# A change to a kernel

A Trainium2 kernel in raw Bass. Each change is traced through the code before it is run; then its result is given, and at the end why.

## The inputs

From the reference program:

~~~python
D_MODEL = 1024
BATCH = 1
SEQ = 512
DEPTH = 1
DEC_BATCH = 1
DEC_SEQ = 32
PAST_LEN = 256
CHUNK = 64
D_CONV = D_MODEL // 2
CONV_A_W = 3
D_SSD = D_MODEL // 2
SSD_HEAD_DIM = 64
SSD_HEADS = D_SSD // SSD_HEAD_DIM
SSD_GROUPS = 2
SSD_HPG = SSD_HEADS // SSD_GROUPS
SSD_STATE = 128
SSD_CONV_W = 4
XBC_DIM = D_SSD + 2 * SSD_GROUPS * SSD_STATE
IN_SIZES = (D_CONV, D_CONV, D_CONV, D_SSD, XBC_DIM, SSD_HEADS)
IN_DIM = sum(IN_SIZES)
D_MIX = D_CONV + D_SSD
N_MEM = 256
MEM_HEADS = 4
MEM_HEAD_DIM = D_MODEL // MEM_HEADS
D_ATT = MEM_HEADS * MEM_HEAD_DIM
PEER_HEADS = 8
N_KEYS = 128
N_EXPERTS = N_KEYS * N_KEYS
PEER_TOPK = 16
PEER_DK = 256
PEER_DK_HALF = PEER_DK // 2
PEER_BLOCK = 128
EPS = 1e-6
kernel_name = "hybrid_stream_conv_ssd_peer_step"
~~~

The reference program's inputs, by name, type and shape:

~~~text
x_prompt: float32 [1, 512, 1024]
x_sample: float32 [1, 32, 1024]
mem_prompt: float32 [1, 256, 1024]
cache_conv_a: float32 [1, 1, 2, 512]
cache_conv_ssd: float32 [1, 1, 3, 1024]
state_ssd: float32 [1, 1, 8, 64, 128]
cache_mem_k: float32 [1, 1, 256, 4, 256]
cache_mem_v: float32 [1, 1, 256, 4, 256]
ln_mix_w: float32 [1, 1024]
w_in: float32 [1, 1024, 3080]
conv_a_w: float32 [1, 3, 512]
conv_s_w: float32 [1, 4, 1024]
conv_s_b: float32 [1, 1024]
dt_bias: float32 [1, 8]
a_log: float32 [1, 8]
d_skip: float32 [1, 8]
ssd_norm_w: float32 [1, 512]
w_out: float32 [1, 1024, 1024]
ln_mem_w: float32 [1, 1024]
mem_norm_w: float32 [1, 1024]
w_mq: float32 [1, 1024, 1024]
w_mk: float32 [1, 1024, 1024]
w_mv: float32 [1, 1024, 1024]
w_mo: float32 [1, 1024, 1024]
ln_ffn_w: float32 [1, 1024]
w_pq: float32 [1, 1024, 2048]
sub_keys: float32 [1, 8, 2, 128, 128]
u_tab: float32 [1, 16384, 1024]
v_tab: float32 [1, 16384, 1024]
final_norm_w: float32 [1024]
~~~

## The kernel

This version passes the check below. Parts that the changes do not touch are left out, as marked.

~~~python
from contextlib import ExitStack
import numpy as np
import concourse.bass as bass
from concourse import mybir
ALU = mybir.AluOpType
ACT = mybir.ActivationFunctionType
AXX = mybir.AxisListType.X
F32 = mybir.dt.float32
U32 = mybir.dt.uint32
P = 128
D = 1024
DC = D // P
# ... lines 13 to 18 left out
PH, NK, TOPK = 8, 128, 16
# ... lines 20 to 27 left out
OH_TOK = 4
CH_TOK = 16
# ... lines 30 to 40 left out
DENSE = [1, 2]
# ... lines 42 to 45 left out
def pos(t):
    return ORDER.index(t)
def dense(g):
# ... lines 49 to 55 left out
    for b in ("gc", "v", "gb", "x0"):
        s += [("in", g, b, m) for m in range(4)]
        if g == 0 and b in ("gc", "v"):
            s += [("memn", "gc v".split().index(b))]
# ... lines 60 to 87 left out
    s += [("keep_x", DENSE[g])]
# ... lines 89 to 99 left out
PE_US = {"const": 1.0, "turn": 1.3, "memn": 1.6, "in": 4.2, "q": 4.2, "pq": 4.2, "z": 3.8, "o": 3.8, "mo": 3.8, "kv": 3.8, "s1": 4, "s2": 6,
         "s3": 8, "s4": 3, "a1": 7, "a2": 6, "sc": 0.9, "kt": 0.6, "sk": 0.6, "dt": 3, "tt": 0.4, "gb": 1.2}
DVE_US = {"turn": 1.4, "memn": 2.4, "in": 0.3, "ca": 2.1, "cs": 2.2, "dt": 3.5, "s1": 2.6, "s2": 2.4, "s3": 4.8, "s4": 1.4, "o": 0.45, "mo": 0.45,
          "a1": 3.8, "norm": 1.2, "keep": 0.3, "rt": 1.9, "smd": 0.8, "tt": 0.6, "oh": 1.9, "final": 1.3, "add": 22.0}
# ... lines 104 to 111 left out
        return 0.0
    return DVE_US.get(x[0], 0.0)
def rt(t, h):
    return [("rt", t, h, k) for k in range(4)]
def soft(t):
    return [("sme", t), ("smd", t)]
def merged(a, b):
    s, na, nb = [], 0, 0
    while na < len(a) or nb < len(b):
        if nb == len(b) or na < len(a) and nb * len(a) >= na * len(b):
            s.append(a[na])
            na += 1
        else:
            s.append(b[nb])
            nb += 1
    return s
def batches(t):
    s = []
    for k in range(0, P // OH_TOK, 2):
        s += [("oh", t, k), ("oh", t, k + 1), ("gb", t, k), ("gb", t, k + 1)]
    return s
def plan():
    work = dense(0)
    lead = work.index(("sc", 0, 0)) + 1
    out, work = work[:lead], work[lead:] + dense(1)
    slots = []
    for i in range(GSTEPS):
        for k in range(TOPK):
            slots += [("g", i, k)]
            slots += [("leave", 0)] * (i == PH + 1 and k == 1) + [("leave", 3)] * (i == 2 * PH + 1 and k == 1)
            slots += [("final", 0)] * (i == 2 * PH and k == 1) + [("final", 3)] * (i == 2 * PH + 1 and k == 8)
        slots += [("ge", i)]
    slots += [("add", GSTEPS - 1)]
    early, mid = 3 * (TOPK + 1), EARLY_SLOTS
    first = [x for h in range(PH) for x in rt(0, h)] + soft(0)
    second = [x for h in range(PH) for x in rt(1, h)] + soft(1)
    extra = first[:4] + merged(first[4:], slots[:TOPK + 1]) + merged(second, slots[TOPK + 1:early])
    extra += [("tt", 1)] + merged(batches(1), slots[early:mid])
    slots = slots[mid:]
    t_pe = t_dve = 0.0
    gone, held, late, odd = set(out), [], [], 0
    for w in work:
        if w[0] in LONG:
            out += held
            t_pe += sum(PE_US["gb"] for x in held if x[0] == "gb")
            held = []
        while (extra or late) and w[0] in LONG and t_dve < t_pe:
            odd += 1
            if late and (odd % 2 or not extra):
                out.append(late.pop(0))
                t_dve += dve_us(out[-1])
                continue
            if not extra:
                break
            x = extra[0]
            if x[0] == "rt" and ("sc", x[1], x[2] // 2) not in gone:
                break
            if x[0] == "oh" and held:
                break
            extra.pop(0)
            if x[0] in ("gb", "tt"):
                held.append(x)
                if x[0] == "tt":
                    break
                continue
            out.append(x)
            t_dve += dve_us(x)
        out.append(w)
        gone.add(w)
        t_pe += PE_US.get(w[0], 0.0)
        t_dve = max(t_dve, t_pe - 10) + dve_us(w)
        if w[0] == "sc" and w[1] == NP and w[2] < 3:
# ... lines 184 to 195 stand in the diff
    cut = slots.index(("g", PH - 1, 0))
    extra = routes[:4] + merged(routes[4:], slots[:cut]) + slots[cut:]
    total, used, nlk = sum(dve_us(x) for x in extra), 0.0, HRING
    out += [("w", b) for b in range(3)]
    for b in range(NBLK):
        if b + 3 < NBLK:
            out.append(("w", b + 3))
        while extra and used < total * (b + 1) / (NBLK - 3):
            x = extra.pop(0)
            out.append(x)
            used += dve_us(x)
        out.append(("vd", b))
        if nlk < NBLK:
            out.append(("lk", nlk))
            nlk += 1
    assert nlk == NBLK
    out += extra + [("fold",), ("leave", NP), ("final", NP)]
    for t in DENSE:
# ... lines 214 to 219 stand in the diff
        return [("sm", "D"), ("hi", "D")]
    if k == "turn":
        return [(("xt", seg[1], seg[2], q), "A" if seg[1] == 2 else "D") for q in range(2)]
    if k == "memn":
        return [(("mt", seg[1], q), "D") for q in range(2)]
    if k == "in":
        _, g, b, m = seg
        return [(seg, "D" if b == "v" or (g == 0 and b[0] == "x" and m % 2) else "A")]
    if k in ("z", "kv", "q", "sk", "pq", "ho"):
        return [(seg, "A")]
    if k == "kt":
# ... lines 231 to 237 stand in the diff
    if k == "s1":
        return [(("tx", seg[1]), "A"), (("tb", seg[1]), "A"), (("ac", seg[1]), "D"), (("cb", seg[1]), "D")]
    if k == "s2":
        return [(("ab", seg[1], 0), "A"), (("ab", seg[1], 1), "A")]
    if k == "s3":
        return [(("yo", seg[1]), "D"), (("yd", seg[1]), "D"), (("st", seg[1]), "D")]
    if k == "s4":
        return [(("yt", seg[1]), "D")]
    if k == "a1":
        return [(("s", seg[1], hp), "A") for hp in range(2)]
    if k == "a2":
        return [(("pt", seg[1], q), "A") for q in range(2)] + [(("ot", seg[1], q), "A") for q in range(2)]
    return []
JOBS = [j for seg in PLAN for j in jobs_of(seg)]
SEQN = {k: n for n, (k, _) in enumerate(JOBS)}
OWNER = dict(JOBS)
ORD = {}
for _own in "AD":
    for _i, _k in enumerate(k for k, o in JOBS if o == _own):
        ORD[_k] = _i
ROOTS = [s for s in PLAN if s[0] in ("norm", "memn", "s4", "leave")]
SCALED = [s for s in ROOTS if s[0] != "leave"]
ROUTED = {s[1:3]: n for n, s in enumerate(x for x in PLAN if x[0] == "rt" and x[3] == 3)}
SOFTS = [s[1] for s in PLAN if s[0] == "sme"]
def routed_up_to(t):
    return max(n for (u, _), n in ROUTED.items() if u == t) + 1
BLOCKS = []
for _g in range(2):
    _l = TG[_g][-1]
    BLOCKS += [("w_in", c + BW * h, ("in", _g, b, 2 * h + 1))
               for b, c in (("gc", 512), ("v", 1024), ("gb", 0), ("x0", 2048), ("x1", 2560)) for h in range(2)]
    BLOCKS += [("w_in", 1536 + BW * q, ("z", _g, q, _l)) for q in range(2)]
    if _g == 0:
        BLOCKS += [(w, BW * q, ("kv", kv, q, 1)) for kv, w in enumerate(("w_mk", "w_mv")) for q in range(4)]
    BLOCKS += [("w_out", BW * q, ("o", _g, q, _l)) for q in range(4)]
    BLOCKS += [("w_mq", BW * q, ("q", _g, 2 * q + 1)) for q in range(4)]
    BLOCKS += [("w_mo", BW * q, ("mo", _g, q, _l)) for q in range(4)]
    BLOCKS += [("w_pq", BW * q, ("pq", _g, 2 * q + 1)) for q in range(8)]
BLOCK_AT = {b: i for i, b in enumerate((w, c, k[1] if k[0] != "kv" else 0) for w, c, k in BLOCKS)}
TOPK_LINKS = 21
def block_at(seg):
    return max([s[1] for s in PLAN[:PLAN.index(seg)] if s[0] == "vd"])
FINALS = [s[1] for s in PLAN if s[0] == "final"]
GAIN_FREE, Y0_READY = block_at(("rt", 3, 3, 3)), block_at(("final", 0))
def step_tile(i):
    return 0 if i < PH else 3 if i < 2 * PH else NP
def step_head(i):
    return i % PH
def step_of(t, h):
    return {0: 0, 3: PH, NP: 2 * PH}[t] + h
def build_program(nc, a, o):
    ctx = ExitStack()
    with ctx:
        def sb(name, shape, dt=F32):
            return ctx.enter_context(nc.sbuf_tensor(name, shape, dt))
        def sem(name):
            return ctx.enter_context(nc.semaphore(name))
        X = sb("X", [P, NT, D])
        XN = sb("XN", [P, NT, D])
        ident = sb("ident", [P, P])
        stk = sb("stk", [P, SAM])
        EPSC = sb("EPSC", [P, 1])
        iota = sb("iota", [P, P])
        GAIN = sb("GAIN", [P, D])
        VB = sb("VB", [P, 3 * HS])
        IDX = sb("IDX", [P, GSTEPS * TOPK], U32)
        EA = sb("EA", [P, HS])
        SS = sb("SS", [P, 32])
        RS = sb("RS", [P, 32])
        MX = sb("MX", [P, 2 * MH])
        PSM = sb("PSM", [P, 4 * MH])
        HST = sb("HST", [P, 2, 512])
        EARLY = sb("EARLY", [P, 1024])
        M = sb("M", [P, 33224])
        PT_ = sb("PEER", [P, 5960])
        PSB = ctx.enter_context(nc.psum_tensor("PSB", [P, 8, 512], F32))
# ... lines 314 to 326 left out
        RING, SCO, ARO = 6144, 14336, 18432
# ... lines 328 to 334 left out
        STG = cut(M, SCO, 2, P, CH_TOK)
# ... lines 336 to 400 left out
        OHF = take_(2 * OH_TOK * 2 * P)
        OH = [cut(OHF, k * OH_TOK * 2 * P, OH_TOK, 2, P) for k in range(2)]
# ... lines 403 to 427 left out
        xd_done, oh_step, oh_done, oh_used, g_out, closed = map(sem, "xd_done oh_step oh_done oh_used g_out closed".split())
# ... lines 429 to 431 left out
        def loc(t, gap=0):
            s0 = TG[group(t)].index(t) * P
# ... lines 434 to 440 left out
        def wait_job(eng, key):
            eng.wait_ge(pe_done, SEQN[key] + 1)
        def wait_drained(eng, key):
            eng.wait_ge(ev[OWNER[key]], ORD[key] + 1)
        def bank_of(key):
            return PSB[:, SEQN[key] % NB, :]
# ... lines 447 to 450 left out
        def softs_before(t):
            return SOFTS.index(t)
# ... lines 453 to 468 left out
        def _(sp):
# ... lines 470 to 538 left out
            def leave(t):
                sp.wait_ge(y_norm, FINALS.index(t) + 1)
                dst = yp[t] if t < NP else o["y_sample"].rearrange("b p d -> (b p) d")
                sp.dma_start(dst, X[0:rows(t), t, :]).then_inc(y_out, 16)
            sp.wait_ge(xs_done, SCALED.index(("norm", 2, NP)) + 1)
# ... lines 544 to 558 left out
            for seg in PLAN:
                if seg[0] == "lk" and seg[1] + SR < NBLK:
# ... lines 561 to 563 left out
                if seg == ("gb", DENSE[1], P // OH_TOK - 1):
# ... lines 565 to 630 left out
        def _(pe):
# ... lines 632 to 658 left out
            def turn(ph, t):
                pe.wait_ge(xs_done, SCALED.index(("norm", ph, t)) + 1)
# ... lines 661 to 668 left out
            def memn(t):
                pe.wait_ge(xs_done, SCALED.index(("memn", t)) + 1)
                for q in range(2):
                    transposes(("mt", t, q), [MEM[:, t, (4 * q + c) * P:(4 * q + c + 1) * P] for c in range(4)])
            def in_(g, b, m):
                if b == "gc" and m == 0:
                    wait_drained(pe, ("xt", 0, TG[g][-1], 1))
                col = {"gc": 512, "v": 1024, "gb": 0, "x0": 2048, "x1": 2560}[b]
# ... lines 677 to 701 left out
            def s1(t):
# ... lines 703 to 706 left out
                cs, lt = loc(t, 3), TG[g].index(t)
# ... lines 708 to 729 left out
            def s3(t):
# ... lines 731 to 734 left out
                elif t == 0:
# ... lines 736 to 755 left out
            def s4(t):
                pe.wait_ge(xs_done, SCALED.index(("s4", t)) + 1)
# ... lines 758 to 777 left out
                for hp in range(2):
                    b = open_job(("s", t, hp))
                    for h in range(2):
                        for j in range(2):
                            c = 2 * (2 * hp + h) + j
                            last = pe.matmul(b[0:n, h * NMEM:(h + 1) * NMEM], QTg[g][:, c, loc(t)], kt_[:, c, :],
                                             start=(j == 0), stop=(j == 1))
                    done(last)
            def a2(t):
                g, n, st = group(t), rows(t), int(t == NP)
                v = V0 if g == 0 else VV[:, st]
                pe.wait_ge(p_done, pos(t) + 1)
                for q in range(2):
                    transposes(("pt", t, q), [PR[0:n, 2 * q + h, mc * P:(mc + 1) * P] for h in range(2) for mc in range(2)])
                wait_drained(pe, ("pt", t, 1))
                if g == 0:
                    wait_drained(pe, ("kv", 1, 3, 1))
                else:
                    pe.wait_ge(vv_in, 32)
                for q in range(2):
                    b = open_job(("ot", t, q))
                    for c in range(4):
                        h = (4 * q + c) // 2
                        for mc in range(2):
                            last = pe.matmul(b[:, c * P:c * P + n], v[:, mc, (4 * q + c) * P:(4 * q + c + 1) * P],
                                             PT[:, 2 * h + mc, 0:n], start=(mc == 0), stop=(mc == 1))
                    done(last)
            def mo(g, q, t):
                if q == 0:
                    wait_drained(pe, ("ot", t, 1))
                token_major(("mo", g, q, t), use_block("w_mo", BW * q, g), rows(t), lambda c: QTg[g][:, c, loc(t)])
            def sk(g, q):
                pe.wait_ge(sk_in, 16 * (g + 1))
                transposes(("sk", g, q), [SK[:, 4 * q + j, :] for j in range(4)])
            def pq(g, m):
                if m == 0:
                    wait_drained(pe, ("xt", 2, TG[g][-1], 1))
                feature_major(("pq", g, m), use_block("w_pq", BW * (m // 2), g), m % 2, XTg[g], NG[g])
            def sc(t, b4):
                g, n = group(t), rows(t)
                if b4 == 0:
                    wait_drained(pe, ("sk", g, 3))
                wait_drained(pe, ("pq", g, 4 * b4 + 3))
                b = open_job(("sc", t, b4))
                for j in range(4):
                    last = pe.matmul(b[0:n, j * P:(j + 1) * P], QPg[g][:, 4 * b4 + j, loc(t)], SKT[:, 4 * b4 + j, :],
                                     start=True, stop=True)
                done(last)
            nbank = [0]
            def small_bank():
                n = nbank[0]
                nbank[0] += 1
                if n >= 2:
                    pe.wait_ge(g_out, n - 1)
                return PSB[:, 6 + n % 2, :]
            settled = []
            def settle():
                if not settled:
                    for key, _ in JOBS[-NB:]:
                        wait_drained(pe, key)
                    settled.append(True)
            def tt(t):
                wait_routed(pe, t)
                pe.wait_ge(gates_done, softs_before(t) + 1)
                parts = [I12[:, t - 1, 0, :], I12[:, t - 1, 1, :], GATE[:, t, :, :].rearrange("p h k -> p (h k)")]
                if t == 1:
                    transposes(("tt", 1), parts)
                    return
                settle()
                pe.wait_ge(g_out, nbank[0])
                for k in range(3):
                    last = pe.transpose(PSB[:, 7, k * P:(k + 1) * P], parts[k], ident[:, :])
# ... lines 850 to 866 stand in the diff
            def lk(b):
                settle()
                if b == 0:
                    pe.wait_ge(xd_done, 2)
                if b >= 2:
                    pe.wait_ge(h_done, b - 1)
                pe.wait_ge(ublk_in[b % SR], 16 * (b // SR + 1))
                for c in range(DC):
                    last = pe.matmul(PSB[:, 4 + b % 2, 0:2 * P], UBLK[:, b % SR, c, :], XN[:, 1:3, c * P:(c + 1) * P], start=(c == 0), stop=(c == DC - 1))
                last.then_inc(lk_done, 1)
            def vd(b):
                pe.wait_ge(vblk_in[b % SR], 16 * (b // SR + 1))
                pe.wait_ge(wr_done, b + 1)
                for t in range(2):
                    for hf in range(2):
                        last = pe.matmul(PSB[:, 2 * t + hf, :], WR[:, b % WRING, t * P:(t + 1) * P],
                                         VBLK[:, b % SR, hf * 512:(hf + 1) * 512], start=(b == 0), stop=(b == NBLK - 1))
                last.then_inc(vd_done, 1)
            def fold():
                pe.wait_ge(v_added, GSTEPS * TOPK)
                pe.wait_ge(g_out, nbank[0])
                for hf in range(2):
                    last = pe.matmul(PSB[0:SAM, 6 + hf, :], stk[:, :], ACC[:, hf * 512:(hf + 1) * 512], start=True, stop=True)
                last.then_inc(fold_done, 1)
            does = {"const": const, "turn": turn, "memn": memn, "in": in_, "dt": dt, "z": z, "oc": oc, "kv": kv, "kt": kt,
                    "s1": s1, "s2": s2, "s3": s3, "s4": s4, "ho": ho, "o": o_, "q": q_, "a1": a1, "a2": a2, "mo": mo,
                    "sk": sk, "pq": pq, "sc": sc, "lk": lk, "tt": tt, "gb": gb, "vd": vd, "fold": fold}
            for seg in PLAN:
                if seg[0] in does:
                    does[seg[0]](*seg[1:])
        @block.scalar
        def _(act):
            def begin(key):
                wait_job(act, key)
                return bank_of(key)
            def drained(ins):
                ins.then_inc(ev["A"], 1)
            nstep = [0]
            def link(ins):
                nstep[0] += 1
                ins.then_inc(act_step, 1)
                act.wait_ge(act_step, nstep[0])
            def root_mean_square(key, junk, x, n, width):
                col = ROOTS.index(key)
                link(act.activation(junk, x, ACT.Square, scale=width ** -0.5, accum_out=SS[0:n, col:col + 1]))
                act.activation(SS[0:n, col:col + 1], SS[0:n, col:col + 1], ACT.Sqrt, bias=EPSC[0:n, :]).then_inc(root_done, 1)
            def norm(ph, t):
                n, g = rows(t), group(t)
                if ph == 0:
                    act.wait_ge(x_in[t], 16)
                else:
                    wait_drained(act, (("o", "mo")[ph - 1], g, 3, t))
                root_mean_square(("norm", ph, t), XN[0:n, t, :], X[0:n, t, :], n, D)
            def turn(ph, t):
                n, g = rows(t), group(t)
                if ph == 2:
                    for q in range(2):
                        b = begin(("xt", 2, t, q)).rearrange("p (c m) -> p c m", c=4)
                        drained(act.copy(XTg[g][:, 4 * q:4 * q + 4, loc(t)], b[:, :, 0:n]))
            def memn(t):
                act.wait_ge(mem_in, 16)
                wait_job(act, "hi")
                root_mean_square(("memn", t), K0[:, 1, :], MEM[:, t, :], P, D)
            def in_(g, b, m):
                if OWNER[("in", g, b, m)] == "D":
                    return
                dst, base, hist = {"gc": (U, 0, 2), "gb": (GB, 0, 0), "x0": (XB, 0, 3), "x1": (XB, 4, 3)}[b]
                ps = begin(("in", g, b, m))
                for s_, d_ in segs(g, hist):
                    last = act.copy(dst[:, base + m, d_], ps[:, s_])
                drained(last)
            def dt(g):
# ... lines 939 to 950 left out
            def z(g, q, t):
                b = begin(("z", g, q, t))
                drained(act.activation(ZS[0:rows(t), TG[g].index(t), q * BW:(q + 1) * BW], b[0:rows(t), 0:BW], ACT.Silu))
            def kv(k, q, mt):
                b = begin(("kv", k, q, mt))
                drained(act.copy((K0, V0)[k][:, mt, q * BW:(q + 1) * BW], b[:, 0:BW]))
            def s1(t):
# ... lines 958 to 961 left out
                drained(act.copy(XTK[0:n], b[0:n, :].rearrange("p (h q) -> p h q", h=HS)))
                b = begin(("tb", t))
                drained(act.copy(BT[0:n, :], b[0:n, 0:256]))
            def s2(t):
                n = rows(t)
                wait_drained(act, ("ac", t))
                for k in range(2):
                    b = begin(("ab", t, k)).rearrange("p (h l) -> p h l", h=4)
                    act.copy(E3[:, HS + 4 * k:HS + 4 * k + 4], b[:, :, n - 1])
# ... lines 971 to 980 left out
                act.wait_ge(y_done, pos(t) + 1)
                root_mean_square(("s4", t), T1[0:n], Y[0:n], n, DSSD)
            def ho(k):
                if k == 0:
                    act.wait_ge(ya_done, 8)
                drained(act.copy(HO[:, k, :], begin(("ho", k))))
            def kt(g, st, q):
                if g == 1:
                    b = begin(("kt", g, st, q)).rearrange("p (c m) -> p c m", c=2)
                    drained(act.copy(KTB[:, st, 2 * q:2 * q + 2, :], b))
            def q_(g, m):
                if g == 1 and m == 0:
                    wait_job(act, ("kt", 1, 1, 3))
                drained(act.copy(QTg[g][:, m, :], begin(("q", g, m))[:, 0:NG[g]]))
            def keep_x(t):
                g = group(t)
                for u in TG[g]:
                    wait_drained(act, ("xt", 2, u, 1))
                act.copy(XN[:, t, :].rearrange("p (c n) -> p c n", c=DC), XTg[g][:, :, loc(t)]).then_inc(xd_done, 1)
            def a1(t):
                n, o4 = rows(t), (pos(t) % 2) * MH
                if t != TG[group(t)][0]:
                    wait_job(act, ("pt", ORDER[pos(t) - 1], 1))
                for hp in range(2):
                    act.wait_ge(mx_done, 2 * pos(t) + hp + 1)
                    b = begin(("s", t, hp))
                    for h in range(2):
                        hh = 2 * hp + h
                        last = act.activation(PR[0:n, hh, :], b[0:n, h * NMEM:(h + 1) * NMEM], ACT.Exp,
                                              bias=MX[0:n, o4 + hh:o4 + hh + 1], scale=MD ** -0.5,
                                              accum_out=PSM[0:n, o4 + hh:o4 + hh + 1])
                    drained(last)
            def a2(t):
                g, n = group(t), rows(t)
                for q in range(2):
                    b = begin(("pt", t, q)).rearrange("p (c m) -> p c m", c=4)
                    drained(act.copy(PT[:, 4 * q:4 * q + 4, 0:n], b[:, :, 0:n]))
                for q in range(2):
                    b = begin(("ot", t, q)).rearrange("p (c m) -> p c m", c=4)
                    drained(act.copy(QTg[g][:, 4 * q:4 * q + 4, loc(t)], b[:, :, 0:n]))
            def sk(g, q):
                b = begin(("sk", g, q))
                drained(act.copy(SKT[:, 4 * q:4 * q + 4, :], b.rearrange("p (c m) -> p c m", c=4)))
            def pq(g, m):
                drained(act.copy(QPg[g][:, m, :], begin(("pq", g, m))[:, 0:NG[g]]))
            def sc(t, b4):
                if (t, b4) == (3, 0):
                    act.wait_ge(xs_done, SCALED.index(("norm", 2, NP)) + 1)
                if (t, b4) == (3, 2):
                    act.wait_ge(outs, 16 * 8)
                b = begin(("sc", t, b4))
                drained(act.copy(score_at(t, b4), b[0:rows(t), :]))
            def soft_exp(t):
                act.wait_ge(lg_done, routed_up_to(t))
                gate = GATES[:, :, :] if t == NP else GATE[:, t, :, :]
                act.activation(gate, gate, ACT.Exp).then_inc(exps_done, 1)
            def gelu(i):
                par = i % 2
                act.wait_ge(u_used, (i + 1) * TOPK)
                act.activation(GH[:, par, :], HID[:, par, :], ACT.Gelu).then_inc(gelu_done, 1)
            def lk(b):
                if b == 0:
                    wait_job(act, ("pq", 1, 15))
                    act.wait_ge(xd_done, 2)
                act.wait_ge(lk_done, b + 1)
                if b >= HRING:
                    act.wait_ge(wr_done, b - HRING + 1)
                act.activation(HR[:, b % HRING, :], PSB[:, 4 + b % 2, 0:2 * P], ACT.Gelu).then_inc(h_done, 1)
            def gb(t, n):
                tok = DENSE.index(t) * P + OH_TOK * n
                c, at = tok // CH_TOK, tok % CH_TOK
                if at == 0 and c < 2:
# ... lines 1053 to 1073 stand in the diff
                if t in DENSE:
                    act.wait_ge(closed, DENSE.index(t) + 2)
                elif t < NP:
                    act.wait_ge(v_added, (step_of(t, PH - 1) + 1) * TOPK)
                else:
                    act.wait_ge(closed, 1)
                root_mean_square(("leave", t), XN[0:n, t, :], X[0:n, t, :], n, D)
            act.wait_ge(const_ok, 1)
            does = {"norm": norm, "turn": turn, "memn": memn, "in": in_, "dt": dt, "cs": cs, "z": z, "kv": kv, "s1": s1, "s2": s2, "s4": s4,
                    "ho": ho, "kt": kt, "q": q_, "a1": a1, "a2": a2, "sk": sk, "pq": pq, "sc": sc,
                    "keep_x": keep_x, "sme": soft_exp, "ge": gelu, "lk": lk, "gb": gb, "leave": leave}
            for seg in PLAN:
                if seg[0] in does:
                    does[seg[0]](*seg[1:])
        @block.vector
        def _(dve):
            def begin(key):
                wait_job(dve, key)
                return bank_of(key)
            def drained(ins):
                ins.then_inc(ev["D"], 1)
            nstep = [0]
            def link(ins):
                nstep[0] += 1
                ins.then_inc(dve_step, 1)
                dve.wait_ge(dve_step, nstep[0])
            def inv_rms(key, n):
                col = ROOTS.index(key)
                dve.wait_ge(root_done, col + 1)
                link(dve.reciprocal(RS[0:n, col:col + 1], SS[0:n, col:col + 1]))
                return RS[0:n, col:col + 1]
            def scaled_drain(key, dst, col, n):
                b = begin(key).rearrange("p (c m) -> p c m", c=4)[:, :, 0:n]
                drained(dve.tensor_tensor(dst, b, bc(SMT[:, col:col + 4].unsqueeze(2), [P, 4, n]), ALU.mult))
            def const():
                b = begin("sm")
                drained(dve.tensor_copy(SMT[:, :], b[:, 0:SM_ROWS]))
                dve.wait_ge(ev["D"], 1)
                b = begin("hi")
                drained(dve.tensor_copy(HST[:, 1, :], b))
                dve.memset(HST[:, 0, :], 0.0).then_inc(hst_done, 1)
            def norm(ph, t):
                n, g = rows(t), group(t)
                rs = inv_rms(("norm", ph, t), n)
                if ph == 2:
                    dve.wait_ge(gain_in, 16)
                    dve.scalar_tensor_tensor(out=XN[0:n, t, :], in0=X[0:n, t, :], scalar=rs, in1=GAIN[0:n, :],
                                             op0=ALU.mult, op1=ALU.mult).then_inc(xs_done, 1)
                    return
                dve.tensor_scalar(XN[0:n, t, :], X[0:n, t, :], rs, None, ALU.mult).then_inc(xs_done, 1)
            def turn(ph, t):
                n, g = rows(t), group(t)
                if (ph, t) == (0, TG[1][0]):
                    dve.wait_ge(xd_done, 1)
                for q in range(2 * (ph < 2)):
                    scaled_drain(("xt", ph, t, q), XTg[g][:, 4 * q:4 * q + 4, loc(t)], (SM_MIX, SM_LMEM)[ph] + 4 * q, n)
            def memn(t):
                rs = inv_rms(("memn", t), P)
                dve.tensor_scalar(MEM[:, t, :], MEM[:, t, :], rs, None, ALU.mult).then_inc(xs_done, 1)
                for q in range(2):
                    scaled_drain(("mt", t, q), MT[:, 4 * q:4 * q + 4, t * P:(t + 1) * P], SM_MEMN + 4 * q, P)
            def in_(g, b, m):
                if b == "gc" and m == 0:
                    dve.wait_ge(const_ok, 2)
                    if g == 1:
                        dve.wait_ge(kept, 3)
                        wait_job(dve, ("sc", 1, 3))
                    dve.tensor_copy(U[:, :, 0:2], HU[:, :, :])
                    last = dve.tensor_copy(XB[:, :, 0:3], HX[:, :, :])
                    if g == 1:
                        dve.tensor_copy(U[:, :, 258:260], SMT[:, SM_HA:SM_HA + 8].rearrange("p (k c) -> p c k", k=2))
                        dve.tensor_copy(XB[:, :, 259:262], SMT[:, SM_HS:SM_HS + 24].rearrange("p (k c) -> p c k", k=3))
# ... lines 1146 to 1178 left out
            def ca(g, c):
                if c == 0:
                    wait_block(g, "gb")
# ... lines 1182 to 1241 left out
            def s1(t):
                n, g = rows(t), group(t)
                lt = TG[g].index(t)
# ... lines 1245 to 1265 left out
            def s3(t):
                n, g, st = rows(t), group(t), int(t == NP)
                lt = TG[g].index(t)
# ... lines 1269 to 1305 left out
            def routing(t, hd):
# ... lines 1307 to 1346 left out
                def experts():
# ... lines 1348 to 1353 left out
                    if t in DENSE:
# ... lines 1355 to 1360 left out
                    if t in DENSE:
                        dve.sem_inc(topk_done, 1)
                    else:
                        at = step_of(t, hd) * TOPK
                        dve.scalar_tensor_tensor(out=IDX[:, at:at + TOPK], in0=EQS[:, 0, :], scalar=float(NK),
# ... lines 1366 to 1369 left out
            def route(t, h, k):
                if k == 0:
                    pieces[(t, h)] = routing(t, h)
                pieces[(t, h)][k]()
            def soft_sum(t):
                gate = GATES[:, :, :] if t == NP else GATE[:, t, :, :]
                n, heads = softs_before(t), 2 if t == NP else PH
                dve.wait_ge(exps_done, n + 1)
                dve.tensor_reduce(GS[:, 0, 0:heads], gate, AXX, ALU.add).then_inc(gates_step, 1)
                dve.wait_ge(gates_step, 2 * n + 1)
                dve.reciprocal(GS[:, 1, 0:heads], GS[:, 0, 0:heads]).then_inc(gates_step, 1)
                dve.wait_ge(gates_step, 2 * n + 2)
                dve.tensor_tensor(gate, gate, bc(GS[:, 1, 0:heads].unsqueeze(2), [P, heads, TOPK]), ALU.mult).then_inc(gates_done, 1)
            def dot(i, s):
                t, par = step_tile(i), i % 2
                ring_in(dve, ua_in, i, s)
                if t == NP and s == 0:
                    dve.wait_ge(relaid_x, 48)
                u = UA[:, s % RR, :]
                dve.tensor_tensor_reduce(u, u, XN[:, t, :], 1.0, 0.0, ALU.mult, ALU.add, HID[:, par, s:s + 1]).then_inc(u_used, 1)
            def weigh(i):
                t, par = step_tile(i), i % 2
                dve.wait_ge(gates_done, softs_before(t) + 1)
                dve.wait_ge(gelu_done, i + 1)
                gate = GATES[:, step_head(i), :] if t == NP else GATE[:, t, step_head(i), :]
                dve.tensor_tensor(WT[:, par, :], gate, GH[:, par, :], ALU.mult).then_inc(w_done, 1)
            def add(i, s):
                t, par, n = step_tile(i), i % 2, i * TOPK + s
                ring_in(dve, va_in, i, s)
                if s == 0:
                    dve.wait_ge(w_done, i + 1)
                row, w = VA[:, s % RR, :], WT[:, par, s:s + 1]
                if n == 2 * PH * TOPK:
                    dve.tensor_scalar(ACC, row, w, None, ALU.mult).then_inc(v_added, 1)
                    return
                acc = ACC if t == NP else X[:, t, :]
                if n:
                    dve.wait_ge(v_added, n)
                dve.scalar_tensor_tensor(out=acc, in0=row, scalar=w, in1=acc, op0=ALU.mult, op1=ALU.add).then_inc(v_added, 1)
            def slot(i, s):
                dot(i, s)
                if i == 0 or s == 0:
                    return
                if s == 1:
                    weigh(i - 1)
                    add(i - 1, 0)
                add(i - 1, s)
            def last_adds(i):
                weigh(i)
                for s in range(TOPK):
                    add(i, s)
            def tt(t):
                if t == 1:
                    b = begin(("tt", 1))
                else:
                    dve.wait_ge(tt_done, 1)
                    b = PSB[:, 7, :]
                last = dve.tensor_copy(TT[:, t - 1, :, :].rearrange("p a k -> p (a k)"), b[:, 0:3 * P])
                if t == 1:
                    drained(last)
                else:
                    last.then_inc(tt_out, 1)
            def fold():
                dve.wait_ge(fold_done, 1)
                for hf in range(2):
                    x = X[0:SAM, NP, hf * 512:(hf + 1) * 512]
                    last = dve.tensor_tensor(x, PSB[0:SAM, 6 + hf, :], x, ALU.add)
                last.then_inc(closed, 1)
            def oh(t, n):
                d = DENSE.index(t)
                m, c = d * P // OH_TOK + n, n * OH_TOK
                if n == 0 and d == 0:
# ... lines 1442 to 1451 stand in the diff
                dve.tensor_tensor(hot, bc(iota[:, :].unsqueeze(1).unsqueeze(1), whole), bc(keys.unsqueeze(3), whole),
                                  ALU.is_equal).then_inc(oh_step, 1)
                dve.wait_ge(oh_step, m + 1)
                first = hot[:, :, 0, :]
                dve.tensor_tensor(first, first, bc(TT[:, d, 2, c:c + OH_TOK].unsqueeze(2), [P, OH_TOK, P]), ALU.mult).then_inc(oh_done, 1)
            def w(b):
                dve.wait_ge(h_done, b + 1)
                if b >= WRING:
                    dve.wait_ge(vd_done, b - WRING + 1)
                k = b // GRP
                if b % GRP == 0:
                    dve.wait_ge(gr_in[k % GRING], 16 * (k // GRING + 1))
                runs = lambda x: x.rearrange("p (c x) -> p c x", c=NCH)
                dve.tensor_tensor(runs(WR[:, b % WRING, :]), runs(HR[:, b % HRING, :]), GR[k % GRING][:, :, b % GRP, :], ALU.mult).then_inc(wr_done, 1)
            def close(t):
                dve.wait_ge(vd_done, NBLK)
                for hf in range(2):
                    x = X[:, t, hf * 512:(hf + 1) * 512]
                    last = dve.tensor_tensor(x, PSB[:, 2 * (t - 1) + hf, :], x, ALU.add)
                last.then_inc(closed, 1)
            def final(t):
                n = rows(t)
                rs = inv_rms(("leave", t), n)
                dve.wait_ge(gain_in, 32)
                x = X[0:n, t, :]
                dve.scalar_tensor_tensor(out=x, in0=x, scalar=rs, in1=GAIN[0:n, :], op0=ALU.mult, op1=ALU.mult).then_inc(y_norm, 1)
            does = {"const": const, "norm": norm, "turn": turn, "memn": memn, "in": in_, "keep": keep, "ca": ca, "cs": cs, "dt": dt, "oc": oc,
                    "kt": kt, "s1": s1, "s2": s2, "s3": s3, "s4": s4, "o": residual("o"), "a1": a1, "mo": residual("mo"),
                    "rt": route, "smd": soft_sum, "g": slot, "add": last_adds, "tt": tt, "fold": fold, "oh": oh, "w": w, "close": close,
                    "final": final}
            for seg in PLAN:
                if seg[0] in does:
                    does[seg[0]](*seg[1:])
_INS = ["x_prompt", "x_sample", "mem_prompt", "cache_conv_a", "cache_conv_ssd", "state_ssd", "cache_mem_k", "cache_mem_v",
        "ln_mix_w", "w_in", "conv_a_w", "conv_s_w", "conv_s_b", "dt_bias", "a_log", "d_skip", "ssd_norm_w", "w_out",
        "ln_mem_w", "mem_norm_w", "w_mq", "w_mk", "w_mv", "w_mo", "ln_ffn_w", "w_pq", "sub_keys", "u_tab", "v_tab",
        "final_norm_w", "u_blocks"]
_OUTS = [("y_prompt", (1, 512, 1024)), ("y_sample", (1, 32, 1024)), ("ca_p", (1, 1, 2, 512)), ("cs_p", (1, 1, 3, 1024)),
         ("st_p", (1, 1, 8, 64, 128)), ("mk", (1, 1, 256, 4, 256)), ("mv", (1, 1, 256, 4, 256)),
         ("ca_s", (1, 1, 2, 512)), ("cs_s", (1, 1, 3, 1024)), ("st_s", (1, 1, 8, 64, 128))]
def kernel(**inputs):
    import numpy as _np
    import concourse.bacc as _bacc
    from concourse import mybir as _mybir
    from concourse.bass_utils import run_bass_kernel_spmd as _run
    nc = _bacc.Bacc("TRN2", target_bir_lowering=False, num_devices=1)
    arrays, ins, outs = {}, {}, {}
    given = dict(inputs)
    given["u_blocks"] = _np.asarray(inputs["u_tab"]).reshape(NBLK, P, DC, P).transpose(0, 3, 2, 1)
    for name in _INS:
        arr = _np.ascontiguousarray(given[name])
        arrays[f"in_{name}"] = arr
        ins[name] = nc.dram_tensor(f"in_{name}", arr.shape, _mybir.dt.from_np(arr.dtype), kind="ExternalInput").ap()
    for name, shape in _OUTS:
        outs[name] = nc.dram_tensor(f"out_{name}", shape, _mybir.dt.float32, kind="ExternalOutput").ap()
    build_program(nc, ins, outs)
    r = _run(nc, [arrays], core_ids=[0])
    return tuple(r.results[0][f"out_{name}"] for name, _ in _OUTS)
~~~

## The check

Each version is built for the chip and then run in the instruction-level simulator with its race detector on. The run must end, and the outputs must be finite and agree with the reference within bounds. A version can fail by a data race, a semaphore race, a deadlock, NaN or inf, wrong values, a read of memory that it has not written, or a refusal by the build. The simulator fills memory that was never written with NaN and refuses most reads of bytes that still belong to an earlier tile. The race detector takes semaphore waits and drains, with what follows from them, as order. Queue order serves between TensorE's matmuls and transposes, except in the row-tile case below; on another engine it does not order a compute instruction's write after an earlier compute instruction's read, whatever the distance. It also counts as data races, when nothing orders them, two engines on one PSUM bank and 32-partition quadrant, reads included; two matmuls from different row tiles of one tiling mode into one bank and quadrant; and two Pool instructions in which different Q7 cores both read or both write the same 16 partitions, the cores being counted from each operand's start partition. A wait on an engine's compute instruction covers its earlier compute instructions. Most reads of SBUF or PSUM bytes last written under another tensor's name are refused, padding included.

## Change 1, to the kernel above

~~~diff
--- before.py
+++ after.py
@@ -184,12 +184,12 @@
             late += rt(2, 2 * w[2]) + rt(2, 2 * w[2] + 1)
     out += held
     ahead = [("lk", b) for b in range(HRING)]
-    lead = merged(late, extra) + ahead[:2] + rt(2, 6) + ahead[2:4] + rt(2, 7) + ahead[4:5] + soft(2)
-    out += lead + ahead[5:6] + slots[:2] + [("tt", 2)]
-    g0 = [("oh", 2, 0), ("oh", 2, 1), ahead[6]]
-    for k in range(0, P // OH_TOK, 2):
-        g0 += [("gb", 2, k), ("gb", 2, k + 1)] + [("oh", 2, k + 2), ("oh", 2, k + 3)] * (k + 2 < P // OH_TOK) + ahead[7 + k // 2:8 + k // 2]
-    g0 += ahead[7 + P // OH_TOK // 2:]
+    out += merged(merged(late, extra), ahead[:4]) + merged(rt(2, 6) + rt(2, 7), ahead[4:8]) + ahead[8:9] + soft(2)
+    out += ahead[9:10] + slots[:2] + [("tt", 2)]
+    g0, n = [], P // OH_TOK
+    for k in range(0, n, 2):
+        g0 += [("oh", 2, k), ("oh", 2, k + 1)] + ahead[10 + k * 13 // n:10 + (k + 2) * 13 // n] + [("gb", 2, k), ("gb", 2, k + 1)]
+    g0 += ahead[23:]
     out += merged(g0, slots[2:G0_SLOTS])
     slots = slots[G0_SLOTS:]
     routes = [x for h in range(PH) for x in rt(3, h)] + soft(3) + [x for h in range(2) for x in rt(NP, h)] + soft(NP)
@@ -214,6 +214,7 @@
         out += [("close", t), ("leave", t), ("final", t)]
     return out
 PLAN = plan()
+SMALL = [s for s in PLAN[PLAN.index(("lk", 0)):] if s[0] == "gb"]
 def jobs_of(seg):
     k = seg[0]
     if k == "const":
@@ -231,7 +232,7 @@
         return [(seg, "A" if seg[1:3] != (0, 0) else "D")]
     if k == "sc":
         return [(seg, "A")]
-    if seg[:2] == ("gb", 1):
+    if k == "gb" and seg not in SMALL:
         return [(seg, "A")]
     if k in ("dt", "o", "mo", "oc") or seg == ("tt", 1):
         return [(seg, "D")]
@@ -850,17 +851,17 @@
                 last.then_inc(tt_done, 1)
             def gb(t, n):
                 m = DENSE.index(t) * P // OH_TOK + n
-                if t == DENSE[0]:
+                if ("gb", t, n) not in SMALL:
                     bank = open_job(("gb", t, n))
                 else:
                     settle()
                     bank = small_bank()
-                    if n == 0:
+                    if t == DENSE[1] and n == 0:
                         pe.wait_ge(tt_out, 1)
                 pe.wait_ge(oh_done, m + 1)
                 for j in range(OH_TOK):
                     last = pe.matmul(bank[:, j * P:(j + 1) * P], OH[m % 2][:, j, 1, :], OH[m % 2][:, j, 0, :], start=True, stop=True)
-                if t == DENSE[0]:
+                if ("gb", t, n) not in SMALL:
                     done(last)
                 else:
                     last.then_inc(oh_used, 1)
@@ -1053,21 +1054,23 @@
                     wait_routed(act, DENSE[0])
                 if at == 0 and c >= 2:
                     act.wait_ge(gs_out[c % 2], 16 * (c // 2))
-                if t == DENSE[0]:
+                small = ("gb", t, n) in SMALL
+                if small:
+                    k = SMALL.index(("gb", t, n))
+                    act.wait_ge(oh_used, k + 1)
+                    bank = PSB[:, 6 + k % 2, :]
+                else:
                     bank = begin(("gb", t, n))
+                copied = act.copy(STG[:, c % 2, :, at:at + OH_TOK], bank.rearrange("p (k i) -> p i k", k=OH_TOK))
+                if small:
+                    copied.then_inc(g_out, 1)
                 else:
-                    act.wait_ge(oh_used, n + 1)
-                    bank = PSB[:, 6 + n % 2, :]
-                copied = act.copy(STG[:, c % 2, :, at:at + OH_TOK], bank.rearrange("p (k i) -> p i k", k=OH_TOK))
-                if t == DENSE[0]:
                     drained(copied)
-                else:
-                    copied.then_inc(g_out, 1)
                 if at + OH_TOK == CH_TOK:
-                    if t == DENSE[0]:
+                    if small:
+                        act.wait_ge(g_out, k + 1)
+                    else:
                         act.wait_ge(ev["A"], ORD[("gb", t, n)] + 1)
-                    else:
-                        act.wait_ge(g_out, n + 1)
                     act.dma_start(spill[c], STG[:, c % 2, :, :].rearrange("p i x -> p (i x)")).then_inc(gs_out[c % 2], 16)
             def leave(t):
                 n = rows(t)
@@ -1442,10 +1445,12 @@
                     wait_drained(dve, ("tt", 1))
                 if n == 0 and d == 1:
                     dve.wait_ge(tt_out, 1)
-                if d == 1 and n >= 2:
-                    dve.wait_ge(oh_used, n - 1)
-                elif m >= 2:
-                    wait_job(dve, ("gb", DENSE[0], m - 2))
+                if m >= 2:
+                    before = ("gb", DENSE[d] if n >= 2 else DENSE[0], (n - 2) % (P // OH_TOK))
+                    if before in SMALL:
+                        dve.wait_ge(oh_used, SMALL.index(before) + 1)
+                    else:
+                        wait_job(dve, before)
                 hot = OH[m % 2]
                 whole = [P, OH_TOK, 2, P]
                 keys = TT[:, d, 0:2, c:c + OH_TOK].rearrange("p a k -> p k a")
~~~

### Trace

1. The diff in its order.
   - Hunk 1 (`plan`): moves `("lk", b)` entries for b = 0 to 9 earlier, those for b = 0 to 7 among `late`, `extra`, `rt(2, 6)` and `rt(2, 7)`. It also reorders `oh`/`gb` of tile 2 around b = 10 to 22.
   - Hunk 2: adds `SMALL`, the list of `gb` entries after `("lk", 0)`.
   - Hunk 3 (`jobs_of`): a `gb` is a job only when it is not in `SMALL`.
   - Hunk 4 (PE `gb`): `SMALL` picks `small_bank` (banks 6, 7) and `oh_used`; otherwise `open_job` and `done`. The `tt_out` wait is limited to tile 2.
   - Hunk 5 (ACT `gb`): bank `6 + k % 2`, waits on `oh_used` and `g_out` at `k + 1`, where k is the index in `SMALL`.
   - Hunk 6 (DVE `oh`): the reuse wait for buffer `OH[m % 2]` names the `gb` two batches back.

2. Is every `lk` emitted once, in order? The pieces are `ahead[:4]`, `ahead[4:8]`, `[8:9]`, `[9:10]`, then the loop, then `ahead[23:]`. With n = 128 // 4 = 32, k = 0 gives `ahead[10:10 + 26 // 32]`, which is empty. k = 2 gives 10 + 0 to 10 + 52 // 32 = 11, so entry 10. k = 16 gives 16 to 10 + 234 // 32 = 17, so entry 16. k = 30 gives 10 + 390 // 32 = 22 to 10 + 416 // 32 = 23, so entry 22. Each trip's upper bound is the next trip's lower bound, so there is neither gap nor repeat. `nlk = HRING` continues after them.

3. Do PE and ACT agree on the bank? PE counts `nbank`, raised only by `small_bank()`, once per `SMALL` entry in plan order. ACT takes `SMALL.index`, also in plan order. The first small `gb` has n = 0 and k = 0: bank 6. The second is bank 7. The third waits `g_out >= 1`, which the first copy's increment meets, before it rewrites bank 6. For the last entry N - 1 the wait is `g_out >= N - 2`, the copy of entry N - 3 on that bank. ACT waits `oh_used >= k + 1`, raised only by small batches on PE. Each of these semaphores has one incrementing engine, so no other increment can meet a wait.

4. Tile-2 transposes use bank 7 too. `tt(2)` does `pe.wait_ge(g_out, nbank[0])`, so every earlier small copy has left banks 6 and 7. It then raises `tt_done`; DVE copies bank 7 and raises `tt_out`. PE's first tile-2 batch waits `tt_out >= 1`, even though its n in `small_bank` is no longer 0. Tile-1 small batches must not wait there, since `tt(2)` comes later, and the condition `t == DENSE[1] and n == 0` keeps them out. A deadlock on `tt_out` is ruled out. `fold` likewise waits on the whole of `nbank`.

5. Settling: `lk(0)` now runs `settle()` earlier, which waits for the last NB jobs to be drained. Does any job stand after it in the plan? Work segments are all emitted before `out += held`, and leftover held batches are placed before the `lk` entries. Remaining `gb` of tile 1 fall after `lk 0` into `SMALL` and are not jobs, whatever their number. An entry between the start of `merged` and `lk 0` remains a job and precedes it. The one other job that could sit in `extra` is `("tt", 1)`. If it came after `lk 0`, `settle` would wait for its drain while PE stood before it, a hang. Whether it leaves `extra` inside the loop depends on `dve_us` of `g` and on the dense list, which are left out. The loop treats `tt` and the `oh` batches as in-loop entries (`if x[0] == "oh" and held: break`), and the split into jobs and `SMALL` serves a boundary inside tile 1's batches. No printed line places `tt` late.

6. After `settle`, `lk` writes banks 4 and 5. All job banks are drained by ACT or DVE before it. `h_done >= b - 1` guards bank reuse. `vd` uses banks 0 to 3. No bank is shared between the small path and `lk`.

7. The OH buffers. For tile 1, n = 2: m = 2, `before = ("gb", 1, 0)`. For n = 31: `("gb", 1, 29)`. For tile 2, n = 0: m = 32, (0 - 2) % 32 = 30 and tile `DENSE[0]`, so `("gb", 1, 30)`; n = 1 gives 31. n = 2 gives `("gb", 2, 0)`. In each case it is batch m - 2. If small, DVE waits `oh_used >= index + 1`; else `wait_job` on `pe_done`. Both are completions of the last of four matmuls; the Trainium skill's TensorE page states that matmuls finish in program order, so one increment covers the four. The write of `hot` is ordered after the read.

8. New order in `g0`: `oh k, oh k+1, lk, gb k, gb k+1`. `oh(2, 2)` waits for `gb(2, 0)`, which stands earlier; `gb(2, 2)` needs `oh_done >= 35`, whose producer stands earlier. PE, ACT and DVE walk `PLAN`, and these waits point backwards, so no cycle forms.

9. The STG chunk that straddles jobs and small batches. A chunk is four batches; suppose the first two are jobs (drained through `ev["A"]`) and the last two are small. Before the spill, ACT waits only `g_out >= k + 1`. Does the DMA see the first two copies? A wait on an engine's compute instruction covers its earlier compute instructions under the stated check, and all four copies are ACT instructions. The reuse wait `gs_out[c % 2] >= 16 * (c // 2)` is untouched, and so is `wait_routed` before chunks 0 and 1.

10. Earlier HR writes. ACT writes `HR[:, b % HRING, :]`, with b = 0 to 8 now before `soft(2)`, whose `lg_done` wait formerly preceded slots 5 and up. Formerly the tile-1 batches also ordered ACT behind DVE through `oh_done` and `oh_used`. If HR slots overlapped tile 2's scores or another DVE buffer, that would be a race. The lines that place HR and `score_at` are left out, so the overlap cannot be shown. Against PE readers, `lk_done` covers everything earlier on PE. The old plan already wrote slots 0 to 4 with head 7 unrouted, which puts those slots clear of head 7's scores only.

11. `lk` operands: `XN[:, 1:3]` is written by `keep_x`, and `xd_done >= 2` is waited on both PE and ACT. `UBLK` comes through `ublk_in`; SP's initial loads are left out. `lk` on SP stays in plan order behind `lk_done`. The new position removes no printed wait from PE.

12. Weighing: bank indices, counts, OH reuse and chunk spill all close on printed lines. The open points are HR's place in memory (a possible race) and `("tt", 1)` relative to `lk 0` (a possible hang), neither shown by a printed line. The riskiest new access is the small batches of tile 1 on banks 6 and 7 beside the tile-2 transposes, closed by `pe.wait_ge(g_out, nbank[0])`. The forecast is a pass, with a data race on HR as the main alternative.

Verdict before the run: it passes the check (chance of passing: 66 in 100).

### Result

The version passed the check.

## Why change 1 passed

A near version deadlocked:

~~~text
DeadlockException: Deadlock detected!
simulate(): machine quiescent with 13 timeline(s) still parked — deadlock:
  Core 0: PE waits for ACT, ACT waits for PE.
  Core 0: PE is stuck at I-5839 (EventSemaphore, just after kernel.py:862): act_drained (Sem120) is 226 and must be >= 227. ACT I-8865 (TensorCopy, kernel.py:1061) would add 1, but comes 1 instruction after I-8863, where ACT is stuck; 5 more instructions would add to it.
  Core 0: ACT is stuck at I-8863 (Activation, kernel.py:1048): lk_done (Sem175) is 0 and must be >= 1. PE I-5850 (Matmult, kernel.py:875) would add 1, but comes 11 instructions after I-5839, where PE is stuck; 127 more instructions would add to it.
[cut]
~~~

From that version to this one (the hunks that bear on the fault; one other is left out):

~~~diff
--- before.py
+++ after.py
@@ -215,4 +215,5 @@
     return out
 PLAN = plan()
+SMALL = [s for s in PLAN[PLAN.index(("lk", 0)):] if s[0] == "gb"]
 def jobs_of(seg):
     k = seg[0]
@@ -232,5 +233,5 @@
     if k == "sc":
         return [(seg, "A")]
-    if seg[:2] == ("gb", 1):
+    if k == "gb" and seg not in SMALL:
         return [(seg, "A")]
     if k in ("dt", "o", "mo", "oc") or seg == ("tt", 1):
@@ -851,15 +852,15 @@
             def gb(t, n):
                 m = DENSE.index(t) * P // OH_TOK + n
-                if t == DENSE[0]:
+                if ("gb", t, n) not in SMALL:
                     bank = open_job(("gb", t, n))
                 else:
                     settle()
                     bank = small_bank()
-                    if n == 0:
+                    if t == DENSE[1] and n == 0:
                         pe.wait_ge(tt_out, 1)
                 pe.wait_ge(oh_done, m + 1)
                 for j in range(OH_TOK):
                     last = pe.matmul(bank[:, j * P:(j + 1) * P], OH[m % 2][:, j, 1, :], OH[m % 2][:, j, 0, :], start=True, stop=True)
-                if t == DENSE[0]:
+                if ("gb", t, n) not in SMALL:
                     done(last)
                 else:
@@ -1054,19 +1055,21 @@
                 if at == 0 and c >= 2:
                     act.wait_ge(gs_out[c % 2], 16 * (c // 2))
-                if t == DENSE[0]:
+                small = ("gb", t, n) in SMALL
+                if small:
+                    k = SMALL.index(("gb", t, n))
+                    act.wait_ge(oh_used, k + 1)
+                    bank = PSB[:, 6 + k % 2, :]
+                else:
                     bank = begin(("gb", t, n))
+                copied = act.copy(STG[:, c % 2, :, at:at + OH_TOK], bank.rearrange("p (k i) -> p i k", k=OH_TOK))
+                if small:
+                    copied.then_inc(g_out, 1)
                 else:
-                    act.wait_ge(oh_used, n + 1)
-                    bank = PSB[:, 6 + n % 2, :]
-                copied = act.copy(STG[:, c % 2, :, at:at + OH_TOK], bank.rearrange("p (k i) -> p i k", k=OH_TOK))
-                if t == DENSE[0]:
                     drained(copied)
-                else:
-                    copied.then_inc(g_out, 1)
                 if at + OH_TOK == CH_TOK:
-                    if t == DENSE[0]:
+                    if small:
+                        act.wait_ge(g_out, k + 1)
+                    else:
                         act.wait_ge(ev["A"], ORD[("gb", t, n)] + 1)
-                    else:
-                        act.wait_ge(g_out, n + 1)
                     act.dma_start(spill[c], STG[:, c % 2, :, :].rearrange("p i x -> p (i x)")).then_inc(gs_out[c % 2], 16)
             def leave(t):
~~~

The weakest place is `settle()`, which `lk` calls first. It runs `for key, _ in JOBS[-NB:]: wait_drained(pe, key)`, so PE holds at `("lk", 0)` until the last jobs are drained. The new `plan` merges `ahead[:4]` into `extra`, which can leave tile-1 `gb` entries behind `("lk", 0)`. The near version still made each one a job through `if seg[:2] == ("gb", 1):`.

Its run shows the cycle. PE needs `act_drained` at 227 and has 226. The ACT TensorCopy that would add 1 comes 1 instruction after the Activation where ACT is stuck on `lk_done`, 0 against 1. PE's own Matmult I-5850 would raise that, 11 instructions past its wait. That copy and 5 more would add to `act_drained`: likely six tile-1 batches, n = 26 to 31, standing after `lk` 0.

This version builds `SMALL` from the plan after `("lk", 0)` and admits only `if k == "gb" and seg not in SMALL:` to `JOBS`. Every `gb` that `settle` can wait for then precedes `lk` 0. The later ones use banks 6 and 7, `oh_used` and `g_out` on both PE and ACT. The deciding rule comes from the code, confirmed by the message: a wait must not cover a job that its engine and partner reach later in `PLAN`.

On a chip. No chip run of this version is shown, and a pass in the simulator leaves that open.

The trace in hindsight. The forecast was right, and step 5 decided it: `gb` entries after `lk 0` "fall after `lk 0` into `SMALL` and are not jobs". That is exactly what the near version lacked, though step 12 ranks banks 6 and 7 as the riskiest place instead.

Step 10 is false in two side remarks, which do not touch the forecast. The old tile-1 batches were jobs, so ACT followed them through `wait_job` on `pe_done`, not `oh_used`, which only tile 2 raised. The old plan also put `lk` 0 and 1 before `rt(2, 6)`, `lk` 2 and 3 before `rt(2, 7)` and `lk` 4 after it, so in plan order only slots 0 to 3 came before head 7 was routed, and slots 0 and 1 before head 6 as well. The recounts in steps 2, 3 and 8 hold, and the straddling chunk supposed in step 9 likely occurs: n = 24 and 25 jobs, 26 and 27 small.

Some steps rest on left-out lines: step 5 on `dve_us` and the dense list, step 10 on HR's placement, and step 11 on SP's `lk` wait, since "behind `lk_done`" is not printed. The pass settles, for the simulator, step 5's doubt about `("tt", 1)` and step 10's about HR.

To carry over. When a plan reorder moves work across a one-time settling wait, check that each job the wait covers is issued and drained before that point on both engines, and that whatever moved past it has left the job list.
